# A change to a kernel

A Trainium2 kernel in raw Bass. Each change is traced through the code before it is run; then its result is given, and at the end why.

## The inputs

From the reference program:

~~~python
D_MODEL = 1024
BATCH = 1
SEQ = 256
DEPTH = 1
RET_HEADS = 4
RET_QK_DIM = 128
RET_V_DIM = 256
RET_CHUNK = 128
RET_QK_W = RET_HEADS * RET_QK_DIM
RET_V_W = RET_HEADS * RET_V_DIM
NA_HEADS = 8
NA_HEAD_DIM = 64
NA_W = NA_HEADS * NA_HEAD_DIM
GRID_W = 64
NA_WIN_ROWS = 8
NA_WIN_COLS = 16
NA_Q_BLOCK_COLS = 16
NA_K_BLOCK_COLS = 32
NA_REL_ROWS = 2 * NA_WIN_ROWS - 1
NA_REL_COLS = 2 * NA_WIN_COLS - 1
D_FF = 2816
RMS_EPS = 1e-6
ROPE_BASE = 10000.0
NEG_INF = -1e30
MIX_SPLITS = (RET_QK_W, RET_QK_W, RET_V_W, RET_V_W, NA_W, NA_W, NA_W, D_MODEL, D_MODEL)
MIX_IN_W = sum(MIX_SPLITS)
DEPTH_2 = 2
N_MIXERS = 2
N_MOBA_LAYERS = (DEPTH_2 + 1) // 2
N_DIFF_LAYERS = DEPTH_2 // 2
MOBA_HEAD_DIM = 64
MOBA_HEADS = D_MODEL // MOBA_HEAD_DIM
MOBA_BLOCK = 256
MOBA_TOPK = 3
MOBA_Q_CHUNK = 16
DIFF_HEAD_DIM = 64
DIFF_HEADS = D_MODEL // (2 * DIFF_HEAD_DIM)
DIFF_Q_BLOCK = 128
D_FF_2 = 4 * D_MODEL
ROPE_THETA = 500000.0
MOBA_ROT = MOBA_HEAD_DIM // 4
LN_EPS = 1e-5
def setup_inputs(seed=0):
    out = dict(first_inputs(seed))
    for name, value in second_inputs(seed + 1).items():
        if name != "x":
            out[name + "_2"] = value
    return out
def setup_inputs(seed=0):
    import zlib
    import numpy as np
    out = dict(_drawn_inputs(seed))
    spreads = {}
    factors = {'na_rel_bias': 8.0,
     'ffn2_post_norm': 3.357,
     'diff_lam_q1_2': 5.783,
     'diff_lam_k1_2': 4.168,
     'diff_lam_k2_2': 3.695,
     'diff_subln_g_2': 8.0}
    for name, (base, spread) in spreads.items():
        noise = np.random.default_rng([zlib.crc32(name.encode()), seed]).standard_normal(out[name].shape)
        drawn = base * np.exp(spread * noise) if base else spread * noise
        out[name] = __import__('jax').numpy.asarray(drawn.astype(out[name].dtype))
    for name, factor in factors.items():
        out[name] = (out[name] * factor).astype(out[name].dtype)
    return out
~~~

## The kernel

This version passes the check below. Parts that the changes do not touch are left out, as marked.

~~~python
from contextlib import ExitStack
import math
import numpy as np
import concourse.bass as bass
from concourse import mybir
ALU = mybir.AluOpType
ACT = mybir.ActivationFunctionType
AX = mybir.AxisListType
F32 = mybir.dt.float32
F32R = mybir.dt.float32r
U32 = mybir.dt.uint32
I32 = mybir.dt.int32
P = 128
SEQ = 256
NT = SEQ // P
D = 1024
KD = D // P
BANK = 512
# ... lines 19 to 31 left out
RET_H, RET_DK, RET_DV = 4, 128, 256
NA_H, NA_D = 8, 64
GRID = 64
# ... lines 35 to 37 left out
ROT = 8
HD = 64
RMS_EPS, LN_EPS, SUBLN_EPS = 1e-6, 1e-5, 1e-5
# ... lines 41 to 46 stand in the diff
              ("gr", 0), ("gr", 1), ("gn", 0), ("gn", 1)]
N_MIX = len(MIX_BLOCKS)
QKV_BLOCKS = [("q", 0), ("k", 0), ("v", 0), ("q", 1), ("k", 1), ("v", 1)]
# ... lines 50 to 52 left out
U_FFN2 = U_MIX + 2 * N_MIX + 2 + 4 + 4
# ... lines 54 to 62 left out
PB_MIX, PB_MOBA = 0, N_MIX
PB_DIFF = N_MIX + len(QKV_BLOCKS)
# ... lines 65 to 67 left out
CH_NA, CH_RET, CH_MERGED, CH_MOBA_O, CH_DIFF_O = 0, 4, 12, 20, 28
# ... lines 69 to 117 left out
        self.sem, self.n = sem, 0
# ... lines 119 to 123 left out
def two_blocks_kernel(nc, d, out):
    with ExitStack() as ctx:
        def sb(name, shape, dt=F32):
            return ctx.enter_context(nc.sbuf_tensor(name, shape, dt))
        def sem(name):
            return ctx.enter_context(nc.semaphore(name))
# ... lines 130 to 138 left out
        hT_hi = sb("hT_hi", [P, 4, SEQ], F32R)
        hT_lo = sb("hT_lo", [P, 4, SEQ], F32R)
        aux = sb("aux", [P, 4096])
# ... lines 142 to 159 left out
        decay = sb("decay", [P, 2 * RET_H])
        dk = sb("dk", [P, 6, 2 * RET_H])
# ... lines 162 to 176 left out
        total = sb("total", [P, 4, 4])
        inv = sb("inv", [P, 4])
        bst = sb("bst", [P, NT, 2, 6])
# ... lines 180 to 185 stand in the diff
            return ps[:, b * BANK:(b + n) * BANK]
        def part(off, n, t=None):
            v = area[:, off:off + n]
            return v if t is None else v.rearrange("p (t n) -> p t n", t=t)
        act_s = part(0, NT * MLP_B, NT)
        hid = part(1024, NT * MLP_B, NT)
        zt = part(2048, NT * D, NT)
        mix_heads = [part(off, 1024) for off in (0, 1024, 4096, 5120)]
        qT, kT, nqT, nkT = [v.rearrange("p (t c n) -> p c t n", c=4, t=NT) for v in mix_heads]
        turned = part(9216, 1024)
        g_ret = part(0, 2048, NT)
        v_nat = part(2048, 2048, NT)
        g_na = v_nat
        nv = part(6144, 1024, NT)
        y_nat = part(7168, 2048, NT)
        silu_rg = [part(0, 1024, NT), part(1024, 1024, NT)]
        stage = [part(7168, 1024, NT), part(8192, 1024, NT)]
        bias = [part(10240, 512, NT), part(10752, 512, NT)]
# ... lines 204 to 210 stand in the diff
        v2 = part(4096, 2048, NT)
        stage2 = [part(6144, 1024, NT), part(7168, 1024, NT)]
        o2 = part(8192, 2048, NT)
        probs = [part(10240, 768), part(11008, 768)]
        moba_probsT = part(11776, 768)
        probs_w, diff_probsT = part(11776, 384), part(12160, 384)
        rope2_t = [part(12544 + 128 * i, 128, NT) for i in range(4)]
        causal = part(13056, 3 * P)
        rot2 = part(13440, 4 * 8 * ROT).rearrange("p (c t n) -> p c t n", c=2, t=NT)
        vec_rows, later_rows, adab_rows = area[0:32, 0:P], area[0:64, 4608:4608 + P], area[0:96, 4608 + P:4608 + 2 * P]
        rel = area[0:REL_USED * NA_H, 11264 - P:11264]
        mod_rows = piece_acc[0:96, 0, 0:P]
        row_a, row_g, row_b = (aux[:, i * D:(i + 1) * D] for i in range(3))
        ffn_hT = [(hT_hi, hT_lo, 0), (hT_hi, hT_lo, 2), (hT2_hi, hT2_lo, 0)]
        mlp_hT = [(hT_hi, hT_lo, 0), (hT2_hi, hT2_lo, 0)]
        turned_hT = [(hT_hi, hT_lo, 0), (hT_hi, hT_lo, 2), (hT2_hi, hT2_lo, 0), (hT2_hi, hT2_lo, 2)]
        turned_lo, turned_sum, turned_sq = part(0, 512, 2), part(512, 512, 2), part(1024, 512, 2)
        relu_t = [aux[:, 1024 + 512 * i:1536 + 512 * i] for i in range(2)]
        rot1 = aux[:, 2048:2304].rearrange("p (c t n) -> p c t n", c=2, t=NT)
        rope1_t = [aux[:, 2304 + 256 * i:2560 + 256 * i] for i in range(4)]
        row_ffn = part(12288, D)
        lam_in, lam_prod = part(4096, 4 * HD, 4), part(4096 + 4 * HD, HD)
        ada_mlp = part(4096, 2 * UNIT)
        squares_of = aux[:, 3584:4096].rearrange("p (t n) -> p t n", t=NT)
        quarter_f32 = [aux[:, 3072:3584], aux[:, 3584:4096]]
        sq_dump = part(0, 4 * BANK, 4)
# ... lines 237 to 254 left out
        ch_act, ch_lo = sem("ch_act"), sem("ch_lo")
# ... lines 256 to 273 left out
        exponent_done, decay_done = sem("exponent_done"), sem("decay_done")
        ret_s, ret_p, ret_y, ret_sq, ret_out = (sem("ret_" + n) for n in ("scores", "probs", "sums", "squares", "out"))
        gate_rg, gated, half_merged, merged = sem("gate_rg"), sem("gated"), sem("half_merged"), sem("merged")
# ... lines 277 to 282 stand in the diff
                                     "outputs", "outputs_out"))
        side_normed, side_gated, side_fin = sem("side_normed"), sem("side_gated"), sem("side_fin")
        mod_fin, mod_T, mod_row, mod_st = sem("mod_fin"), sem("mod_T"), sem("mod_row"), sem("mod_st")
# ... lines 286 to 296 left out
        def out_part(s, t, n):
            return bank(OUT_BANK[s] + 2 * t + n)
        def tile(t):
            return slice(t * P, (t + 1) * P)
        def half_cols(h):
            return slice(h * BANK, (h + 1) * BANK)
        def last_cols(i):
            return slice(BANK + i * BANK // 2, BANK + (i + 1) * BANK // 2)
        @block.sync
        def _(sp):
            def slot_free(u):
                if u >= RING:
                    sp.wait_ge(w_used, u + 1 - RING)
            def unit(u, src, k):
                slot_free(u)
                dst = w_raw[:, ring_slot(u), :].rearrange("p (k n) -> p k n", k=k)
                sp.dma_start(dst, src).then_inc(w_landed[ring_slot(u)], 32)
            def swiglu_in(u, w, i, half):
                slot_free(u)
                dst = w_raw[:, ring_slot(u), :].rearrange("p (k g f) -> p k g f", k=4, g=2)
                for g in range(2):
                    src = w[:, 4 * half:4 * half + 4, g, i * FF_B:(i + 1) * FF_B]
                    sp.dma_start(dst[:, :, g, :], src).then_inc(w_landed[ring_slot(u)], 16)
            def swiglu(u0, w_in, w_out):
                w_in = w_in.rearrange("(k p) (g f) -> p k g f", p=P, g=2)
                w_out = w_out.rearrange("(b k p) n -> p b k n", p=P, k=2)
                def out_unit(u, i):
# ... lines 324 to 326 left out
                    sp.dma_start(dst, src).then_inc(w_landed[ring_slot(u)], 32)
# ... lines 328 to 368 left out
            def late_heads(n, half):
                blocks = [head_dram[n].rearrange("y i k -> i y k")[:, :, 32 * a:32 * a + 32] for a in range(4)]
                sp.wait_ge(head_turned, n + 1)
                for a in range(4):
                    sp.dma_start(blocks[a], late_turned[half][32 * a:32 * a + 32, :].rearrange("p (y j) -> p y j", j=32))\
                        .then_inc(late_saved, 16)
                sp.wait_ge(late_saved, 64 * (n - 3))
                sp.dma_start(late_queries[half].rearrange("p (x n) -> p x n", n=P),
# ... lines 377 to 389 left out
            def first_half(w, half):
                dst = w_raw[:, 0, :].rearrange("p (k g f) -> p k g f", k=4, g=2)
                w = w.rearrange("(k p) (g f) -> p k g f", p=P, g=2)
                for g in range(2):
                    sp.dma_start(dst[:, 2 * half:2 * half + 2, g, :], w[:, 2 * half:2 * half + 2, g, 0:FF_B])\
                        .then_inc(w_landed[0] if half else first_landed, 16)
            def quarter_in(t, h):
                sp.dma_start(x[:, t, half_cols(h)], d["x"][0, tile(t), half_cols(h)]).then_inc(ld_x[t][h], 16)
            quarter_in(0, 0)
            first_half(d["ffn1_w_in"][0], 0)
            quarter_in(1, 0)
            first_half(d["ffn1_w_in"][0], 1)
# ... lines 402 to 420 stand in the diff
            qkv_out(U_MOBA, d["moba_w_in_2"][0], d["moba_w_out_2"][0], 4)
            mlp(U_MLP1, 0)
            qkv_out(U_DIFF, d["diff_w_in_2"][0], d["diff_w_out_2"][0], 6)
            mlp(U_MLP2, 1)
            for t in range(NT):
                for h in range(2):
                    if (t, h) == (1, 1):
                        continue
                    if (t, h) == (0, 1):
                        sp.wait_ge(side_fin, 1)
                    else:
                        sp.wait_ge(x_fin, max(2 * t + h, 1))
                    sp.dma_start(out[0, tile(t), half_cols(h)], x[:, t, half_cols(h)]).then_inc(stored, 16)
            for i in range(2):
                cols = last_cols(i)
                sp.wait_ge(x_fin, 3 + i)
                sp.dma_start(out[0, tile(1), cols], x[:, 1, cols]).then_inc(stored, 16)
            sp.wait_ge(stored, 16 * (NT * 2 + 1))
        @block.tensor
        def _(pe):
# ... lines 441 to 446 left out
            def in_unit(u, lhs, c0, banks, first, last, ch=None, part=False, tiles=range(NT), middle=None):
# ... lines 448 to 450 left out
                for t in tiles:
                    for k in range(4):
# ... lines 453 to 455 left out
                        if t == 0 and ch is not None:
                            pe.wait_ge(ch_lo, ch + c + 1)
                        mm = three(bank(banks[t]), lhs[0][:, c, tile(t)], lhs[1][:, c, tile(t)], rhi[:, k, :],
# ... lines 459 to 461 left out
                    elif part:
                        mm.then_inc(part_done, 1)
            def down_part(u, h, c0, t, n, first, last):
                rhi = hi_w[:, ring_slot(u), :].rearrange("p (k n) -> p k n", k=2)
                rlo = lo_w[:, ring_slot(u), :].rearrange("p (k n) -> p k n", k=2)
                for k in range(2):
                    mm = three(bank(2 * t + n), h[0][:, h[2] + c0 + k, tile(t)], h[1][:, h[2] + c0 + k, tile(t)],
# ... lines 469 to 513 left out
            def entry_unit(u, b, t, block, half, between=None):
# ... lines 515 to 521 left out
                for k in range(4):
# ... lines 523 to 526 left out
                    mm = three(bank(4 + 2 * block + t), xT_hi[:, 4 * half + k, tile(t)], xT_lo[:, 4 * half + k, tile(t)],
# ... lines 528 to 541 left out
            def by_high(u, t, k):
                c, rhi = 4 * u + k, opening_parts(u)[0]
                pe.matmul(bank(4 + t), xT_hi[:, c, tile(t)], rhi[:, k, :], start=c == 0, stop=False)
                pe.matmul(bank(4 + t), xT_lo[:, c, tile(t)], rhi[:, k, :], start=False, stop=False)
            def by_low(u, t, k):
                c, rlo = 4 * u + k, opening_parts(u)[1]
                return pe.matmul(bank(4 + t), xT_hi[:, c, tile(t)], rlo[:, k, :], start=False, stop=c == KD - 1)
# ... lines 549 to 710 left out
            def mlp(s, u0, b0, t0):
                def up_turned(j):
# ... lines 713 to 720 left out
                    for f in range(2):
                        dst, cols = bank(pair + f), slice(f * P, (f + 1) * P)
# ... lines 723 to 785 left out
            def ret_outputs(h):
                pe.wait_ge(ret_p, h + 1)
                pe.wait_ge(proj_out, PB_MIX + 5 + h // 2)
                if h >= 2:
                    pe.wait_ge(ret_out, h - 1)
# ... lines 791 to 797 left out
            def na_scores_of(pair):
                pe.wait_ge(head_landed, 4 * 16)
                pe.wait_ge(ret_p, RET_H)
                if pair >= 1:
                    pe.wait_ge(at_m, 2 * pair)
                for e in range(2):
                    row = slice(NA_D * e, NA_D * e + NA_D)
# ... lines 805 to 807 left out
                                       start=True, stop=True)
                mm.then_inc(at_s, 2)
# ... lines 810 to 817 stand in the diff
                        src = na_probs[h % 2][:, t * SEQ + m * P:t * SEQ + (m + 1) * P]
# ... lines 819 to 832 stand in the diff
                    slot = 2 * b + half
                    if slot >= 3:
# ... lines 835 to 837 left out
                        later_vectors_T()
                    if 0 <= slot - 10 < RET_H:
# ... lines 840 to 853 stand in the diff
            for n in range(2):
                pe.wait_ge(proj_out, PB_MIX + N_MIX - 1 + n)
                pair = 6 - 2 * n
                in_unit(u + n, hT, 0, [pair, pair + 1], True, True)
            pe.wait_ge(ch_lo, CH_RET + KD)
# ... lines 859 to 865 left out
            pe.wait_ge(ch_lo, CH_MERGED + 4)
# ... lines 867 to 869 left out
            for t in range(NT):
                in_unit(u + 7, hT, 0, [5, 7], True, False, tiles=[t])
                in_unit(u + 8, xT, 4, [4, 6], False, True, CH_MERGED, part=True, tiles=[t])
# ... lines 873 to 875 left out
                in_unit(u + 9, xT, 4, [5, 7], False, True, CH_MERGED, part=True, tiles=[t])
            swiglu(S_FFN2, U_FFN2, B_FFN2, x, (0, PIECES_A))
            def attention(s, u0, pb, hb, ab, ch_o, diff):
                def heads_T(n):
# ... lines 880 to 883 left out
                    if n >= 2:
                        pe.wait_ge(at_m, ab + 4)
                    transposes(stage2[n % 2], 0, 4, 0).then_inc(headT, 1)
                def scores(c):
# ... lines 888 to 890 left out
                    pe.wait_ge(at_m, ab + c)
                    for e in range(2):
                        row = slice(HD * e, HD * e + HD)
# ... lines 894 to 898 left out
                def outputs_taken(c):
                    if diff:
                        pe.wait_ge(at_out, c)
                    else:
                        pe.wait_ge(ch_lo, ch_o + c)
                def weights_T(c):
                    if diff:
# ... lines 906 to 912 stand in the diff
                    for j in range(n):
                        off = 2 * BANK + j * P
# ... lines 915 to 921 stand in the diff
                    if not diff:
                        mine = [slice(HD * e, HD * e + HD) for e in range(2)]
                        v_of = [slice(c * P + HD * e, c * P + HD * e + HD) for e in range(2)]
# ... lines 925 to 930 left out
                        mm.then_inc(at_o, 1)
                        return
                    v_of = slice(c * P, c * P + P)
                    pe.matmul(ps[:, off:off + P], diff_probsT[:, 0:P], v2[:, 0, v_of], start=True, stop=True)
                    pe.matmul(ps[:, off + P:off + SEQ], diff_probsT[:, P:2 * P], v2[:, 0, v_of], start=True, stop=False)
                    pe.matmul(ps[:, off + P:off + SEQ], diff_probsT[:, 2 * P:3 * P], v2[:, 1, v_of],
                              start=False, stop=True).then_inc(at_o, 1)
                def outputs_T(pair):
# ... lines 939 to 942 left out
                    else:
                        pe.wait_ge(at_m, ab + 8)
# ... lines 945 to 952 left out
                def last_chunks(n, t, ks):
# ... lines 954 to 956 left out
                    for k in ks:
                        if t == 0:
                            pe.wait_ge(ch_lo, ch_o + 4 + k + 1)
                        mm = three(bank(4 + n + 2 * t), xT_hi[:, 4 + k, tile(t)], xT_lo[:, 4 + k, tile(t)],
# ... lines 961 to 967 left out
                for slot, between, events in DIFF_SLOTS if diff else MOBA_SLOTS:
                    if 3 <= slot < 14:
                        for t in range(NT):
                            if slot < 12:
                                proj(u0, pb, slot // 2, slot % 2, tiles=[t])
                            else:
                                n = slot - 12
                                if slot == 12 and t == 0 and diff:
                                    pe.wait_ge(ch_lo, ch_o + 4)
# ... lines 977 to 1001 left out
            attention(S_MOBA, U_MOBA, PB_MOBA, 0, NA_H, CH_MOBA_O, False)
            mlp(S_MLP1, U_MLP1, B_MLP1, T_MLP1)
            attention(S_DIFF, U_DIFF, PB_DIFF, 4, NA_H + 8, CH_DIFF_O, True)
            mlp(S_MLP2, U_MLP2, B_MLP2, T_MLP2)
        @block.scalar
        def _(act):
            def split_hi(u):
# ... lines 1009 to 1011 left out
                act.activation(hi_w[:, ring_slot(u), :], w_raw[:, ring_slot(u), :], ACT.Copy).then_inc(w_hi, 1)
            def split_hi_half(u, h):
                cols = slice(h * UNIT // 2, (h + 1) * UNIT // 2)
                act.wait_ge(w_landed[ring_slot(u)], landed(u))
                ins = act.activation(hi_w[:, ring_slot(u), cols], w_raw[:, ring_slot(u), cols], ACT.Copy)
                if h == 1:
                    ins.then_inc(w_hi, 1)
            def chunk_his(first, n, off, dst, dst0, scale=None):
                for k in range(n):
                    act.wait_ge(chunksT, first + (k | 1) + 1 - (CH_RET + KD if first >= CH_DIFF_O else CH_RET))
                    src = ps[:, off(k):off(k) + SEQ]
                    act.activation(dst[:, dst0 + k, :], src, ACT.Copy,
                                   scale=1.0 if scale is None else scale[:, k:k + 1]).then_inc(ch_act, 1)
            def quarter_out(b, t, h, scale, offset=None):
# ... lines 1026 to 1029 left out
                for c in range(4):
                    k = 4 * h + c
                    src = bank(quarter_bank(b, t, h))[:, c * P:(c + 1) * P]
                    dst = quarter_f32[quarter_buffer(b, t, h)][:, c * P:(c + 1) * P]
                    if offset is None:
                        ins = act.activation(dst, src, ACT.Copy, scale=scale[:, k:k + 1])
# ... lines 1036 to 1117 left out
            def swiglu(u0, b0, n, between=None):
                def activation(b, i):
                    act.wait_ge(w_used, u0 + 2 if i == 0 else u0 + 3 * i + 1 + (i == N_FF - 1) * -1)
                    if i >= 1:
                        act.wait_ge(hid_done, b)
                    for t in range(NT):
                        pair = 4 + 2 * (i % 2)
                        ins = act.activation(act_s[:, t, 0:FF_B], ps[:, (pair + t) * BANK:(pair + t) * BANK + FF_B],
                                             ACT.Silu, scale=rstd_x[:, t:t + 1])
                    ins.then_inc(act_done, 1)
                def hidden_hi(b, i):
# ... lines 1129 to 1131 left out
                    act.activation(hi[:, c0:c0 + 2, :], ps[:, off:off + 2 * SEQ].rearrange("p (c n) -> p c n", c=2),
                                   ACT.Copy).then_inc(hidT_hi, 1)
# ... lines 1134 to 1158 left out
            def mlp(u0, b0, t0):
                def activation(b, i):
                    act.wait_ge(w_used, u0 + 2 if i == 0 else u0 + 4 * i)
                    if i >= 1:
                        act.wait_ge(hid_done, b)
                    pair = 4 + 2 * (i % 2)
                    act.activation(act_s, bank(pair, 2).rearrange("p (t n) -> p t n", t=NT), ACT.Relu)\
                       .then_inc(act_done, 1)
                def hidden_hi(b, i):
# ... lines 1168 to 1170 left out
                    act.activation(hi[:, c0:c0 + 4, :], bank(pair, 2).rearrange("p (c n) -> p c n", c=4),
                                   ACT.Copy).then_inc(hidT_hi, 1)
                def low_part(j):
# ... lines 1174 to 1176 left out
                    pair = bank(4 + 2 * (j % 2), 2).rearrange("p (f s n) -> p f s n", f=2, s=2)
                    act.activation(turned_lo, pair[:, :, 1, :], ACT.Copy).then_inc(up_low, 1)
                def turned_hi(j):
                    act.wait_ge(up_sq, t0 + j + 1)
                    hi, _, c0 = turned_hT[j % 4]
                    act.activation(hi[:, c0:c0 + 2, :], turned_sq, ACT.Copy).then_inc(turned_hi_done, 1)
# ... lines 1183 to 1207 left out
            act.activation(table_in[:, 1:2], table_in[:, 0:1], ACT.Copy)
# ... lines 1209 to 1211 left out
            for c in (2, 3):
                src = ps[:, first_chunk(c):first_chunk(c) + P]
                act.activation(xT_hi[:, c, tile(0)], src, ACT.Copy, scale=f1[:, c:c + 1]).then_inc(first_x_hi, 1)
            act.wait_ge(first_landed, 32)
            for k in range(2):
                cols = slice(k * BANK, (k + 1) * BANK)
                act.activation(hi_w[:, 0, cols], w_raw[:, 0, cols], ACT.Copy).then_inc(first_hi, 1)
            act.wait_ge(w_landed[0], 32)
            for k, done in ((2, first_hi), (3, w_hi)):
                cols = slice(k * BANK, (k + 1) * BANK)
                act.activation(hi_w[:, 0, cols], w_raw[:, 0, cols], ACT.Copy).then_inc(done, 1)
# ... lines 1223 to 1225 left out
            for k in range(2):
                cols = slice(k * BANK, (k + 1) * BANK)
                act.activation(hi_w[:, 1, cols], w_raw[:, 1, cols], ACT.Copy).then_inc(first_hi, 1)
            act.activation(hi_w[:, 1, UNIT // 2:UNIT], w_raw[:, 1, UNIT // 2:UNIT], ACT.Copy).then_inc(w_hi, 1)
# ... lines 1230 to 1238 left out
            def mix_out(b):
# ... lines 1240 to 1245 left out
                if name == "rg" and j == 0:
                    act.wait_ge(ret_s, RET_H)
                if name == "gr":
# ... lines 1249 to 1254 stand in the diff
                    dst = {"rq": stage[0][:, t, :], "rk": stage[1][:, t, :], "nq": stage[0][:, t, :],
                           "nk": stage[1][:, t, :], "rv": v_nat[:, t, col], "nv": nv[:, t, :],
                           "rg": silu_rg[j][:, t, :], "gr": g_ret[:, t, col], "gn": g_na[:, t, col]}[name]
                    ins = act.activation(dst, bank(4 + 2 * (b % 2) + t), func, scale=rstd_x[:, t:t + 1])
                ins.then_inc(proj_out, 1)
            u = U_MIX
# ... lines 1261 to 1272 stand in the diff
                    act.wait_ge(ret_sq, h)
                    if h >= 2:
                        act.wait_ge(ret_out, h - 1)
# ... lines 1276 to 1282 left out
                    act.wait_ge(exponent_done, h + 1)
                    act.activation(decays[h % 2], decays[h % 2], ACT.Exp).then_inc(decay_done, 1)
                if 0 <= slot - 15 < NA_H:
# ... lines 1286 to 1301 stand in the diff
            for slot in range(2 * N_MIX, 2 * N_MIX + 5):
                split_hi(u + slot + AHEAD)
            chunk_his(CH_MERGED, 4, lambda k: 6 * BANK + k * SEQ, hT_hi, 0)
            for slot in range(2 * N_MIX + 5, 2 * N_MIX + 7):
# ... lines 1306 to 1311 left out
            def attention(u0, pb, hb, ab, ch_o, diff):
                def project_out(b):
# ... lines 1314 to 1320 left out
                    for t in range(NT):
                        dst = v2[:, t, j * BANK:(j + 1) * BANK] if name == "v" else stage2[n % 2][:, t, :]
# ... lines 1323 to 1329 stand in the diff
                    act.activation(dst[:, 0:n], ps[:, 2 * BANK:2 * BANK + n], ACT.Copy).then_inc(at_p, 1)
                def exps(c):
                    act.wait_ge(at_m, ab + c + 1)
# ... lines 1333 to 1336 left out
                    for e in range(2):
                        for t, cols in enumerate([slice(0, P), slice(P, 3 * P)]):
# ... lines 1339 to 1342 left out
                def squares(c):
                    act.wait_ge(at_o, ab + c + 1)
# ... lines 1345 to 1351 left out
                def modulation_rows(n):
                    act.wait_ge(mod_T, n + 1)
                    rows, off = (32, 3 * BANK + SEQ) if n else (64, 3 * BANK)
                    act.activation(mod_rows[0:rows, :], ps[0:rows, off:off + P], ACT.Copy).then_inc(mod_row, 1)
# ... lines 1356 to 1362 left out
                def output_hi(c):
                    act.wait_ge(at_o, ab + c + 1)
                    act.activation((hT_hi if c < 4 else xT_hi)[:, c, :], ps[:, 3 * BANK + SEQ:4 * BANK], ACT.Copy)\
                       .then_inc(ch_act, 1)
                def last_heads_out():
# ... lines 1368 to 1370 left out
                    act.activation(k2T[1], bank(0, 2).rearrange("p (c n) -> p c n", c=4), ACT.Copy).then_inc(headT_out, 1)
# ... lines 1372 to 1438 left out
            attention(U_MOBA, PB_MOBA, 0, NA_H, CH_MOBA_O, False)
# ... lines 1440 to 1442 left out
            attention(U_DIFF, PB_DIFF, 4, NA_H + 8, CH_DIFF_O, True)
# ... lines 1444 to 1457 left out
        def _(vec):
# ... lines 1459 to 1478 left out
            def chunk_los(first, n, off, hi, lo, dst0, scale=None):
                for k in range(n):
                    vec.wait_ge(ch_act, first + (k | 1) + 1)
# ... lines 1482 to 1488 left out
                    ins.then_inc(ch_lo, 1)
# ... lines 1490 to 1735 left out
            def mod_columns(n, b, c0, cols):
                vec.wait_ge(mod_sums, n)
                for g in range(4):
                    rows = slice(32 * g, 32 * g + 32)
# ... lines 1740 to 1906 left out
            def low_half(u, h):
                cols = slice(h * UNIT // 2, (h + 1) * UNIT // 2)
# ... lines 1909 to 1923 left out
            second = [bank(quarter_bank(0, 1, 0))[:, c * P:(c + 1) * P] for c in range(4)]
# ... lines 1925 to 1952 left out
            for slot in range(2 * N_MIX):
                if 0 <= slot - 15 < NA_H:
# ... lines 1955 to 1960 left out
                    if h == 0:
                        vec.wait_ge(ret_y, RET_H)
                    else:
                        vec.wait_ge(at_e, h)
                    then(vec.scalar_tensor_tensor(out=na_scores, in0=bank(h % 2), scalar=-NA_D ** -0.5,
                                                  in1=bias[h % 2].rearrange("p t n -> p (t n)"),
                                                  op0=ALU.mult, op1=ALU.subtract))
                    vec.tensor_reduce(top[:, 0, 0, :], na_scores.rearrange("p (t n) -> p t n", t=NT), AX.X, ALU.min)\
                       .then_inc(at_m, 1)
                if 0 <= slot - 16 < NA_H:
                    h = slot - 16
                    vec.wait_ge(at_e, h + 1)
                    vec.wait_ge(na_shares, h)
                    then(vec.reciprocal(inv[:, 0:NT], total[:, h % 2, 0:NT]))
# ... lines 1975 to 1980 stand in the diff
                    n = slot // 2 - 1
                    vec.wait_ge(proj_out, PB_MIX + n + 1)
                    if n == 1:
                        vec.wait_ge(rot_done, 1)
                    for t in range(NT):
                        rows = stage[n][:, t, :].rearrange("p (h c n) -> p h c n", h=RET_H, c=2)
                        a, b = rows[:, :, 0, :], rows[:, :, 1, :]
                        cos, sin = (rot1[:, i, t, :].unsqueeze(1).broadcast_to([P, RET_H, 64]) for i in range(2))
                        tm = [rope1_t[i].rearrange("p (h n) -> p h n", h=RET_H) for i in range(4)]
# ... lines 1990 to 2006 left out
                if 0 <= slot - 9 < RET_H:
# ... lines 2008 to 2012 left out
                    vec.scalar_tensor_tensor(out=ret_probs[h % 2], in0=bank(h % 2), scalar=RET_DK ** -0.5,
                                             in1=decays[h % 2], op0=ALU.mult, op1=ALU.mult).then_inc(ret_p, 1)
                if slot in (5, 6, 10, 11):
# ... lines 2016 to 2019 left out
                    vec.scalar_tensor_tensor(out=decays[h % 2], in0=relu_t[1], scalar=decay[:, RET_H + h:RET_H + h + 1],
                                             in1=decay_tmp, op0=ALU.mult, op1=ALU.add).then_inc(exponent_done, 1)
                if 0 <= slot - 11 < RET_H:
# ... lines 2023 to 2029 left out
                    ins.then_inc(ret_out, 1)
                if slot in (16, 18):
                    j = slot // 2 - 8
                    vec.wait_ge(proj_out, PB_MIX + 8 + j)
# ... lines 2034 to 2043 stand in the diff
                return bank(first, 2).rearrange("p (t n) -> p t n", t=NT)
            u = U_MIX + 2 * N_MIX
            cols = [slice(0, BANK), slice(BANK, 2 * BANK)]
            chunk_los(CH_RET, KD, lambda k: k * SEQ, xT_hi, xT_lo, 0)
            split_lo(u + AHEAD)
            for n in range(2):
                vec.wait_ge(w_used, u + n + 1)
                vec.wait_ge(proj_out, PB_MIX + N_MIX)
# ... lines 2052 to 2063 left out
            chunk_los(CH_MERGED, 4, lambda k: 6 * BANK + k * SEQ, hT_hi, hT_lo, 0)
# ... lines 2065 to 2072 left out
            def attention(u0, pb, hb, ab, ch_o, diff):
                def rotate(n):
# ... lines 2075 to 2079 left out
                    rows = buf.rearrange("p t (h n) -> p t h n", n=HD)
                    a, b = rows[:, :, :, 0:ROT], rows[:, :, :, ROT:2 * ROT]
# ... lines 2082 to 2092 left out
                def heads_out(n):
# ... lines 2094 to 2096 left out
                    vec.tensor_copy(k2T[n // 2], bank(0, 2).rearrange("p (c n) -> p c n", c=4)).then_inc(headT_out, 1)
                def scores(c):
                    vec.wait_ge(at_s, ab + c + 1)
                    if c >= 1:
                        vec.wait_ge(at_e, ab + c - 1)
# ... lines 2102 to 2108 stand in the diff
                                out=probs[c % 2][:, e * 3 * P:(e + 1) * 3 * P][:, cols], in0=bank(e)[:, cols],
                                in1=causal[:, cols], scale=-HD ** -0.5, scalar=3.0e38, op0=ALU.add, op1=ALU.min,
                                accum_out=top[:, c % 2, e, t:t + 1])
# ... lines 2112 to 2118 stand in the diff
                    then(vec.reciprocal(inv[:, 0:NT], second))
                    then(vec.scalar_tensor_tensor(out=inv[:, NT:2 * NT], in0=first, scalar=lam[:, 0:1], in1=inv[:, 0:NT],
                                                  op0=ALU.mult, op1=ALU.mult))
                    for t, cols in enumerate([slice(0, P), slice(P, 3 * P)]):
# ... lines 2123 to 2126 left out
                def shares(c):
                    vec.wait_ge(at_e, ab + c + 1)
# ... lines 2129 to 2132 left out
                    for t, cols in enumerate([slice(0, P), slice(P, 3 * P)]):
# ... lines 2134 to 2167 left out
                def outputs(c):
# ... lines 2169 to 2175 left out
                    else:
                        vec.wait_ge(ch_act, ch_o + c + 1)
                        hi, lo = (hT_hi, hT_lo) if c < 4 else (xT_hi, xT_lo)
                        vec.tensor_tensor(lo[:, c, :], ps[:, off:off + SEQ], hi[:, c, :].bitcast(F32), ALU.subtract)\
                           .then_inc(ch_lo, 1)
# ... lines 2181 to 2271 left out
        def _(pool):
# ... lines 2273 to 2312 left out
            pool.wait_ge(rel_in, 16 * NA_H)
            pool.dma_start(rel_dram.rearrange("r (q c) -> r q c", c=P),
                           rel.unsqueeze(1).broadcast_to([REL_USED * NA_H, GRID, P])).then_inc(rel_out, 16)
            pool.wait_ge(rel_out, 16)
            def bias_of(h):
                if h >= 2:
                    pool.wait_ge(at_m, h - 1)
                for r in range(GRID_R):
                    src = bass.AP(tensor=rel_dram.tensor, offset=(h * REL_USED + GRID_R - 1 - r) * GRID * P + GRID - 1,
                                  ap=[[P - 1, GRID], [GRID * P, GRID_R], [1, GRID]])
                    rows = slice((r % 2) * GRID, (r % 2 + 1) * GRID)
# ... lines 2324 to 2326 left out
            def heads_exchanged(n, src, dst):
                pool.wait_ge(head_turned, n + 1)
                for a in range(4):
                    rows = slice(32 * a, 32 * a + 32)
                    pool.dma_start(head_dram[n].rearrange("y i k -> i y k")[:, :, rows],
                                   src[rows, :].rearrange("p (y j) -> p y j", j=32)).then_inc(head_saved, 16)
# ... lines 2333 to 2412 left out
~~~

## The check

Each version is built for the chip and then run in the instruction-level simulator with its race detector on. The run must end, and the outputs must be finite and agree with the reference within bounds. A version can fail by a data race, a semaphore race, a deadlock, NaN or inf, wrong values, a read of memory that it has not written, or a refusal by the build. The simulator fills memory that was never written with NaN and refuses most reads of bytes that still belong to an earlier tile.

## Change 1, to the kernel above

~~~diff
--- before.py
+++ after.py
@@ -41,6 +41,8 @@
 ALPHA = 4.0 ** 0.25
 LAMBDA_INIT = 0.8 - 0.6 * math.exp(-0.3)
 NEG = -1e30
+NA_SENT = 6
+NA_KEPT = NA_H - NA_SENT
 MIX_COLS = {"rq": 0, "rk": 512, "rv": 1024, "rg": 2048, "nq": 3072, "nk": 3584, "nv": 4096,
             "gr": 4608, "gn": 5632}
 MIX_BLOCKS = [("rq", 0), ("rk", 0), ("nq", 0), ("nk", 0), ("rv", 0), ("rv", 1), ("nv", 0), ("rg", 0), ("rg", 1),
@@ -180,6 +182,7 @@
         last = sb("last", [P, 8])
         rel_dram = nc.dram_tensor("rel_scratch", (REL_USED * NA_H, GRID * P), F32, kind="Internal").ap()
         head_dram = nc.dram_tensor("head_scratch", (8, 32, 32, P), F32, kind="Internal").ap()
+        na_dram = nc.dram_tensor("na_scratch", (NA_SENT, 16, 32, P), F32, kind="Internal").ap()
         mod_dram = nc.dram_tensor("mod_scratch", (96, P), F32, kind="Internal").ap()
         ps = ctx.enter_context(nc.psum_tensor("ps", [P, 8 * BANK], F32))
         def bank(b, n=1):
@@ -204,7 +207,9 @@
         scr = [part(11264 + 512 * i, 512) for i in range(5)]
         ret_probs, decays = scr[0:2], scr[2:4]
         decay_tmp = scr[4]
-        na_scores, na_probs, na_probsT = scr[0], scr[1:3], scr[3:5]
+        na_scores, na_probs = scr[0], scr[1:3]
+        na_probsT = [part(2048 + 512 * h, 512) for h in range(4)] + scr[3:5] + [part(9216 + 512 * h, 512) for h in range(2)]
+        na_turned_P = [aux[:, 3072 + 512 * i:3584 + 512 * i] for i in range(2)]
         late_queries, late_turned = [part(0, 1024), part(1024, 1024)], [part(8192, 1024), part(3072, 1024)]
         q2T = [v.rearrange("p (t c n) -> p c t n", c=4, t=NT) for v in late_queries]
         k2T = [part(2048, 1024, 4), part(3072, 1024, 4)]
@@ -277,6 +282,7 @@
         rel_zero, rel_in, rel_out, bias_in = (sem(n) for n in ("rel_zero", "rel_in", "rel_out", "bias_in"))
         at_norm = sem("at_norm")
         na_shares = sem("na_shares")
+        na_turned, na_saved, na_landed = sem("na_turned"), sem("na_saved"), sem("na_landed")
         at_shares = sem("at_shares")
         at_s, at_m, at_e, at_w, at_t, at_p, at_sq, at_o, at_out = (
             sem("at_" + n) for n in ("scores", "max", "exp", "weights", "weightsT", "weightsT_out", "squares",
@@ -402,19 +408,37 @@
             quarter_in(0, 1)
             quarter_in(1, 1)
             swiglu(U_FFN1, d["ffn1_w_in"][0], d["ffn1_w_out"][0])
+            def na_save(h):
+                sp.wait_ge(na_turned, h + 1)
+                for a in range(4):
+                    rows = slice(32 * a, 32 * a + 32)
+                    sp.dma_start(na_dram[h].rearrange("y i k -> i y k")[:, :, rows],
+                                 na_turned_P[h % 2][rows, :].rearrange("p (y j) -> p y j", j=32)).then_inc(na_saved, 16)
+            def na_load(h):
+                sp.wait_ge(na_saved, 64 * (h + 1))
+                sp.dma_start(na_probsT[h].rearrange("p (x n) -> p x n", n=P),
+                             na_dram[h].rearrange("(x b) i n -> (b i) x n", b=4)).then_inc(na_landed, 16)
+            def na_sent(slot):
+                if 0 <= slot - 23 < NA_SENT:
+                    na_load(slot - 23)
+                if 0 <= slot - 22 < NA_SENT:
+                    na_save(slot - 22)
             w_mix = d["w_mix_in"][0].rearrange("(k p) n -> p k n", p=P)
             for b, (name, j) in enumerate(MIX_BLOCKS):
                 for half in range(2):
                     square(U_MIX + 2 * b + half, w_mix, MIX_COLS[name] // BANK + j, half)
+                    na_sent(2 * b + half)
             u = U_MIX + 2 * N_MIX
             w_na = d["w_na_out"][0].rearrange("(k p) n -> p k n", p=P)
             w_ret = d["w_ret_out"][0].rearrange("(k p) n -> p k n", p=P)
             w_mo = d["w_mix_out"][0].rearrange("(k p) n -> p k n", p=P)
             for n in range(2):
                 square(u + n, w_na, n, 0)
+                na_sent(2 * N_MIX + n)
             for n in range(2):
                 for half in range(2):
                     square(u + 2 + 2 * n + half, w_ret, n, half)
+                    na_sent(2 * N_MIX + 2 + 2 * n + half)
             for i in range(4):
                 square(u + 6 + i, w_mo, i % 2, i // 2)
             swiglu(U_FFN2, d["ffn2_w_in"][0], d["ffn2_w_out"][0])
@@ -810,8 +834,8 @@
             def na_weights_T(h):
                 pe.wait_ge(na_shares, h + 1)
                 pe.wait_ge(ret_out, RET_H)
-                if h >= 1:
-                    pe.wait_ge(at_p, h)
+                if h > NA_SENT:
+                    pe.wait_ge(at_p, h - NA_SENT)
                 for m in range(NT):
                     for t in range(NT):
                         off = 2 * BANK + m * SEQ + t * P
@@ -819,14 +843,20 @@
                         mm = pe.transpose(ps[:, off:off + P], src, ident[:, :])
                 mm.then_inc(at_t, 1)
             def na_outputs_of(pair):
-                pe.wait_ge(at_p, 2 * pair + 2)
+                if 2 * pair < NA_SENT:
+                    pe.wait_ge(na_landed, 16 * (2 * pair + 2))
+                else:
+                    pe.wait_ge(at_p, NA_KEPT)
                 pe.wait_ge(proj_out, PB_MIX + 7)
-                pe.wait_ge(ch_lo, CH_NA + pair)
+                pe.wait_ge(ret_out, RET_H)
+                if pair >= 2:
+                    pe.wait_ge(ch_lo, CH_NA + pair - 1)
+                off = 3 * BANK + pair % 2 * SEQ
                 for m in range(NT):
                     for e in range(2):
                         h = 2 * pair + e
-                        mm = pe.matmul(ps[NA_D * e:NA_D * e + NA_D, 3 * BANK:3 * BANK + SEQ], nv[:, m, h * NA_D:(h + 1) * NA_D],
-                                       na_probsT[e][:, m * SEQ:(m + 1) * SEQ], start=m == 0, stop=m == NT - 1)
+                        mm = pe.matmul(ps[NA_D * e:NA_D * e + NA_D, off:off + SEQ], nv[:, m, h * NA_D:(h + 1) * NA_D],
+                                       na_probsT[h][:, m * SEQ:(m + 1) * SEQ], start=m == 0, stop=m == NT - 1)
                 mm.then_inc(at_o, 2)
             for b in range(N_MIX):
                 for half in range(2):
@@ -840,14 +870,16 @@
                         ret_outputs(slot - 10)
                     if 0 <= slot - 8 < RET_H:
                         ret_scores(slot - 8)
-                    if 0 <= slot - 18 < NA_H and slot % 2 == 0:
-                        na_outputs_of(slot // 2 - 9)
-                    if 0 <= slot - 16 < NA_H:
+                    if slot in (20, 22, 24):
+                        na_outputs_of(slot // 2 - 10)
+                    if slot == 24:
+                        na_outputs_of(3)
+                    if NA_SENT <= slot - 16 < NA_H:
                         na_weights_T(slot - 16)
                     if 0 <= slot - 14 < NA_H and slot % 2 == 0:
                         na_scores_of(slot // 2 - 7)
             pe.wait_ge(gated, 2)
-            pe.wait_ge(at_p, NA_H)
+            pe.wait_ge(at_p, NA_KEPT)
             pe.wait_ge(ch_lo, CH_NA + 4)
             chunks_of(y_nat, 0, KD, 0)
             u = U_MIX + 2 * N_MIX
@@ -906,7 +938,7 @@
                         pe.wait_ge(at_w, c + 1)
                     else:
                         pe.wait_ge(at_shares, c + 1)
-                    pe.wait_ge(at_p, ab + c)
+                    pe.wait_ge(at_p, ab - NA_SENT + c)
                     if c == 4 and not diff:
                         outputs_taken(c)
                     src, n = (probs_w, 3) if diff else (probs[c % 2], 6)
@@ -915,7 +947,7 @@
                         mm = pe.transpose(ps[:, off:off + P], src[:, j * P:(j + 1) * P], ident[:, :])
                     mm.then_inc(at_t, 1)
                 def outputs(c):
-                    pe.wait_ge(at_p, ab + c + 1)
+                    pe.wait_ge(at_p, ab - NA_SENT + c + 1)
                     outputs_taken(c)
                     pe.wait_ge(proj_out, pb + 3 * (c // 4) + 3)
                     off = 3 * BANK + SEQ
@@ -1249,6 +1281,7 @@
                     act.wait_ge(gated, 2)
                 if name == "gn":
                     act.wait_ge(ret_y, RET_H)
+                    act.wait_ge(at_o, 4)
                 func = {"rg": ACT.Silu, "gr": ACT.Sigmoid, "gn": ACT.Sigmoid}.get(name, ACT.Copy)
                 col = slice(j * BANK, (j + 1) * BANK)
                 for t in range(NT):
@@ -1261,12 +1294,10 @@
             for slot in range(2 * N_MIX):
                 if slot % 2 == 0 and slot >= 2:
                     mix_out(slot // 2 - 1)
-                if 0 <= slot - 17 < NA_H:
+                if NA_SENT <= slot - 17 < NA_H:
                     h = slot - 17
-                    act.wait_ge(at_t, h + 1)
-                    if h >= 2:
-                        act.wait_ge(at_o, 2 * (h // 2))
-                    act.activation(na_probsT[h % 2], bank(2), ACT.Copy).then_inc(at_p, 1)
+                    act.wait_ge(at_t, h - NA_SENT + 1)
+                    act.activation(na_probsT[h], bank(2), ACT.Copy).then_inc(at_p, 1)
                 if 0 <= slot - 11 < RET_H:
                     h = slot - 11
                     act.wait_ge(ret_y, h + 1)
@@ -1286,16 +1317,16 @@
                     h = slot - 15
                     act.wait_ge(at_m, h + 1)
                     if h >= 2:
-                        act.wait_ge(at_t, h - 1)
+                        act.wait_ge(na_turned, h - 1)
                     for t in range(NT):
                         ins = act.activation(na_probs[h % 2][:, t * SEQ:(t + 1) * SEQ], na_scores[:, t * SEQ:(t + 1) * SEQ],
                                              ACT.Exp, scale=-1.0, bias=top[:, 0, 0, t:t + 1],
                                              accum_out=total[:, h % 2, t:t + 1])
                     ins.then_inc(at_e, 1)
-                if 0 <= slot - 19 < NA_H and slot % 2 == 1:
-                    pair = (slot - 19) // 2
+                for pair in {21: (0,), 23: (1,), 25: (2, 3)}.get(slot, ()):
+                    off = 3 * BANK + pair % 2 * SEQ
                     act.wait_ge(at_o, 2 * pair + 2)
-                    act.activation(hT_hi[:, pair, :], ps[:, 3 * BANK:3 * BANK + SEQ], ACT.Copy).then_inc(ch_act, 1)
+                    act.activation(hT_hi[:, pair, :], ps[:, off:off + SEQ], ACT.Copy).then_inc(ch_act, 1)
                 split_hi(u + slot + AHEAD)
             mix_out(N_MIX - 1)
             chunk_his(CH_RET, KD, lambda k: k * SEQ, xT_hi, 0)
@@ -1323,7 +1354,7 @@
                         ins = act.activation(dst, bank(4 + 2 * (b % 2) + t), ACT.Copy)
                     ins.then_inc(proj_out, 1)
                 def weights_out(c):
-                    act.wait_ge(at_t, ab + c + 1)
+                    act.wait_ge(at_t, ab - NA_SENT + c + 1)
                     act.wait_ge(at_o, ab + c)
                     n = 3 * P if diff else 6 * P
                     dst = diff_probsT if diff else moba_probsT
@@ -1975,6 +2006,13 @@
                     both = na_probs[h % 2].rearrange("p (t n) -> p t n", t=NT)
                     vec.tensor_tensor(both, both, inv[:, 0:NT].unsqueeze(2).broadcast_to([P, NT, SEQ]), ALU.mult)\
                        .then_inc(na_shares, 1)
+                    if h < NA_SENT:
+                        vec.wait_ge(na_shares, h + 1)
+                        if h >= 2:
+                            vec.wait_ge(na_saved, 64 * (h - 1))
+                        vec.transpose(na_turned_P[h % 2].rearrange("p (m t k) -> p m t k", m=NT, t=NT),
+                                      na_probs[h % 2].rearrange("p (t m k) -> p m t k", m=NT, t=NT))\
+                           .then_inc(na_turned, 1)
                 if slot == 4:
                     later_vectors()
                 if slot in (2, 4):
@@ -2034,10 +2072,10 @@
                     vec.wait_ge(ret_out, RET_H)
                     col = slice(j * BANK, (j + 1) * BANK)
                     vec.tensor_tensor(y_nat[:, :, col], y_nat[:, :, col], silu_rg[j], ALU.mult).then_inc(gated, 1)
-                if 0 <= slot - 19 < NA_H and slot % 2 == 1:
-                    pair = (slot - 19) // 2
+                for pair in {21: (0,), 23: (1,), 25: (2, 3)}.get(slot, ()):
+                    off = 3 * BANK + pair % 2 * SEQ
                     vec.wait_ge(ch_act, CH_NA + pair + 1)
-                    vec.tensor_tensor(hT_lo[:, pair, :], ps[:, 3 * BANK:3 * BANK + SEQ], hT_hi[:, pair, :].bitcast(F32),
+                    vec.tensor_tensor(hT_lo[:, pair, :], ps[:, off:off + SEQ], hT_hi[:, pair, :].bitcast(F32),
                                       ALU.subtract).then_inc(ch_lo, 1)
                 split_lo(U_MIX + slot + AHEAD)
             def both(first):
@@ -2102,7 +2140,7 @@
                     if diff and c >= 2:
                         vec.wait_ge(at_w, c - 1)
                     elif not diff and c >= 2:
-                        vec.wait_ge(at_t, ab + c - 1)
+                        vec.wait_ge(at_t, ab - NA_SENT + c - 1)
                     for e in range(2):
                         for t, cols in enumerate([slice(0, P), slice(P, 3 * P)]):
                             ins = vec.tensor_tensor_reduce(
@@ -2112,7 +2150,7 @@
                     ins.then_inc(at_m, 1)
                 def combine(c):
                     vec.wait_ge(at_e, ab + c + 1)
-                    vec.wait_ge(at_t, ab + c)
+                    vec.wait_ge(at_t, ab - NA_SENT + c)
                     first, second = total[:, c % 4, 0:NT], total[:, c % 4, NT:2 * NT]
                     vec.scalar_tensor_tensor(out=head_eps[:, c % 4, :], in0=first, scalar=P * SUBLN_EPS, in1=first,
                                              op0=ALU.mult, op1=ALU.mult)
~~~

### Trace

**1. Hunks in order.**
- Constants: `NA_SENT = 6`, `NA_KEPT = 2`.
- DRAM `na_dram` (6, 16, 32, 128).
- `na_probsT` becomes eight buffers: area 2048..4096 (heads 0-3), `scr[3:5]` at 12800..13824 (4, 5) and 9216..10240 (6, 7). `na_turned_P` is aux 3072..4096.
- Semaphores `na_turned`, `na_saved`, `na_landed`.
- SP: `na_save`, `na_load`, `na_sent` at slots 22 to 28.
- PE: `na_weights_T` for heads 6, 7 only. `na_outputs_of` uses both halves of bank 3, at slots 20, 22, 24, 24.
- ACT: a `gn` wait, `at_t`/`at_p` recounted, the `na_turned` wait, pair copies at slots 21, 23, 25, 25.
- VectorE: 32x32 transposes for heads 0-5, and the low parts at the same slots.
- Attention: `at_p`/`at_t` offsets reduced by 6.

**2. Does the DRAM exchange give the layout that the matmul reads?** The transpose reads (m, t, k) order and writes it contiguously. Partition 32a+i, column (m, t, 32c+j) then holds the probability of query 32a+j in tile t and key (m, 32c+i). `na_save` puts it at `na_dram[y=(m,t,c), i, 32a+j]`, with y = 8m+4t+c. `na_load` takes y as (x b), so the partition is 32c+i and the column is 128(2m+t)+q. The matmul slices `m * SEQ:(m + 1) * SEQ`, as with the old transposes. Both sides of each save are [32, 16, 32]. Both sides of a load hold 128 x 4 x 128 elements. The values are right.

**3. Can `na_saved` be met by the wrong DMAs?** At slot 23+h SP runs `na_load(h)`, which waits for 64(h+1), and only then `na_save(h+1)`. Heads' saves therefore never overlap in flight. The vector wait `64 * (h - 1)` protects `na_turned_P[h % 2]`. For h=2 the value 64 means that save 0 is complete. This closes.

**4. Can `na_landed` be met by the wrong DMAs?** Pair 0 waits for 32, and load 2 also increments this semaphore. The Trainium skill, on DMAs, warns that two in flight on one semaphore can fill each other's count. Load 2 is at SP slot 25, behind `slot_free`, which waits `w_used` for U_MIX+26-RING. PE issues pair 0's wait in slot 20, with `w_used` at U_MIX+21 before it and +22 after unit 21. RING=4 puts load 2 after pair 0's wait, while RING≥5 does not. RING's line is left out. Each ring slot costs 16 KiB over raw, high and low, as low lies on raw's bytes. The printed area, aux, xT, hT and x already take over 100 KiB of 208 KiB. Pair 1 (value 64, load 4 at slot 27) has the same distance. Pair 2 waits for all 96. A small doubt remains.

**5. Deadlock?** Pair 0 at PE slot 20 needs load 1 at SP slot 24, whose unit waits for U_MIX+25-RING. With RING=4 that is U_MIX+21, just reached. Pair 1 at slot 22 needs load 3 at SP slot 26, which needs +23. Pair 2 at slot 24 needs load 5 at slot 28, which needs +25. All are reached. Vector slot 18, h=2, waits `na_saved` 64. Save 0 at SP slot 22 needs +19, PE's unit 18, whose low part was split before vector slot 18. Vector slot 21, h=5, waits 256: save 3 at SP slot 25 needs unit 21, which follows pair 0. ACT's h=7 at slot 22 waits `na_turned` 6, from vector slot 21. No cycle appears with RING=4. A RING of 3 would hang, but its value is not printed.

**6. Are the new buffers free?** Area 2048..4096 is `v_nat`, last read by the retention outputs. The first neighbourhood score step on VectorE waits `ret_y, RET_H`, and load 0 follows it through `na_turned`. `g_na` overwrites it after `at_o` 4, when pairs 0 and 1 are read. `turned` at 9216 has been exchanged before `head_landed` 64. `scr[3]` and `scr[4]` are past `ret_p` 4. `rope1_t[3]` at aux 3072..3328 belongs to slots 2 and 4. `na_probs` is protected by `na_turned` h-1: head 6 waits for 5, head 7 for 6. These close.

**7. Recounts.** `at_t` and `at_p` end at 2 in the mixer instead of 8. With `ab` = 8, `ab - NA_SENT + c` starts at 2. With `ab` = 16 it starts at 10, after eight increments in MoBA. `at_o` still totals 8. ACT waits `at_t` 1 and 2 for heads 6 and 7. These agree.

**8. Bank 3 with two halves: can PE write one half while another engine reads the other?** Formerly each pair waited `ch_lo, CH_NA + pair`, so the previous pair was fully evacuated. Now `off = 3 * BANK + pair % 2 * SEQ`, with `if pair >= 2: pe.wait_ge(ch_lo, CH_NA + pair - 1)`. One bank is 512 columns, so both halves are bank 3. The matmuls of a pair cover all four quadrants, as e=0 and e=1 write partitions 0-63 and 64-127. The Trainium skill's PSUM page states that two engines on one bank and quadrant collide even at disjoint columns, reads against reads included.

**9. Pairs 2 and 3 by hand.** PE slot 24 issues pair 2, which increments `at_o` to 6. It then issues pair 3, which waits `at_p` 2, `ch_lo` 2 and older counts. Neither is an evacuation of pair 2. ACT slot 25 waits `at_o` ≥ 6 and reads bank 3 columns 0-255. PE may be writing columns 256-511 of bank 3 at that time. No semaphore orders the two.

**10. The readers.** ACT copies pair 2 and increments `ch_act`, then copies pair 3 as soon as `at_o` is 8. VectorE wakes at `ch_act` CH_NA+3 and reads pair 2 in bank 3 while ACT reads pair 3 there. Nothing separates these either. Elsewhere the kernel guards this exact case: `chunk_los` waits `first + (k | 1) + 1` and `chunk_his` waits for `(k | 1)`, so both chunks of one bank are written or read before the next engine enters.

**11. Pairs 0 and 1.** Pair 1 on PE has no `ch_lo` wait. It could be ordered after pair 0's readers only through the weight splits of unit 22. Those depend on AHEAD, whose line is left out. Steps 9 and 10 do not need it.

**12. Weighing.** The exchange, the counts and the buffer lifetimes hold. `na_landed` and RING leave a smaller doubt. The fault that printed lines establish is the shared bank 3: PE writing pair 3 against ACT reading pair 2, then ACT and VectorE reading it together. The forecast is a PSUM bank conflict reported as a data race.

Verdict before the run: it fails with a data race (chance of passing: 24 in 100).

### Result

The version failed with a data race.

~~~text
PsumBankConflict: PSUM bank conflict (core 0): PE WRITE(ps) and the earlier Activation READ(ps) both use PSUM bank 3, partitions 0-31, and nothing orders them: the earlier instruction is Activation instruction #183 and engine PE is only synchronized with Activation instructions through #177.
Prior Instruction I-7220 : ACT Activation wait:S[at_outputs]>=2 out=[dt.float32r@hT_hi_set:[[1024, 128], [1, 256]]] in=[dt.float32@ps_set+1536:[[4096, 128], [1, 256]], 0, 1, 0] func=ActivationFunctionType.Copy  update:S[ch_act]++1
Current Instruction I-2238 :  PE Matmult wait:S[ret_out]>=4 out=[dt.float32@ps_set+1792:[[4096, 64], [1, 256]]] in=[dt.float32@area_set+3072:[[13824, 128], [1, 256]], dt.float32@area_set+6272:[[13824, 128], [1, 64]]] start_tensor_calc=True stop_tensor_calc=False tile_size=(128, 64) tile_position=(0, 0) 
~~~

## Trying a fix

The PE write starts at ps 1792 = 3 * 512 + 256 and reads area 3072, `na_probsT[2]`, and 6272, head 2 of `nv`: it is pair 1. Activation #183 waits for `at_o` 2 and reads ps 1536: it copies pair 0. PE is synchronized only through Activation #177. Both halves are bank 3, and both accesses include partitions 0-31. Step 11 left this meeting open; steps 8 to 10 show the same slip for pairs 2 and 3. The change's `if pair >= 2:` with `CH_NA + pair - 1` set it off: pair 1 waits for no evacuation, and pair 3 only for pair 1's. A repair that keeps every pair in bank 3 can let both readers leave it before any later pair is written. One PE wait covers every pair, because `ch_lo` follows `ch_act`.

~~~diff
--- before.py
+++ after.py
@@ -850,6 +850,5 @@
                 pe.wait_ge(proj_out, PB_MIX + 7)
                 pe.wait_ge(ret_out, RET_H)
-                if pair >= 2:
-                    pe.wait_ge(ch_lo, CH_NA + pair - 1)
+                pe.wait_ge(ch_lo, CH_NA + pair)
                 off = 3 * BANK + pair % 2 * SEQ
                 for m in range(NT):
~~~

Pair n now starts after n low parts, so no pair is written or read beside another in bank 3. The new risk is a deadlock. Pairs 1 and 2 wait for readers of slots 21 and 23. Pair 3 waits at PE slot 24 for pair 2's readers in slot 25, which likely need only units through 24, already used. ACT takes pair 2 before it waits for pair 3. A hidden fault in `na_landed` or a left-out count remains possible. Chance of passing: 80 in 100.

The patched version passed the check.

The run confirms that the one wait cures the race and that the build and simulator meet no deadlock; the patched version was not run on a chip. It gives up writing any pair while the pair before it is evacuated, pair 2 beside pair 1 included, so the alternating halves no longer allow any overlap. "only for pair 1's" is inexact: the old count of 2 covered pairs 0 and 1. The forecast's unit counts guessed at left-out lines.

## Why change 1 failed

The deciding rule is on the PSUM page of the Trainium skill: two engines must not use one bank and quadrant unordered, even at disjoint columns, reads included. Before the change, `pe.wait_ge(ch_lo, CH_NA + pair)` protected these lines, since the low part follows the copy.

A chip would be harmed whenever the accesses overlap: the page reports `PSUM_COLLISION`, status 1004 and wrong data. That overlap on a chip is not run.

The trace in hindsight. The forecast was right. Step 8 decided it. Step 12 holds, but it names a later pair, "PE writing pair 3 against ACT reading pair 2", while the report was of an earlier one.

Steps 9 and 10 describe accesses that the printed code leaves unordered, though no message reports them; the patched version has neither.

Step 11 left pairs 0 and 1 open because AHEAD is not printed; the message settles that nothing orders them. Steps 4 and 5 rested on a guessed RING. The patched version keeps both the `na_landed` and the ring waits, and its run in the simulator met neither a semaphore race nor a hang; it was not run on a chip.

To carry over. When a change splits one PSUM bank into halves used alternately and relaxes the evacuation wait, check from the first pair on that each write, and each pair of readers on different engines, is ordered by bank and quadrant rather than by column range.
